# A change to a kernel

A Trainium2 kernel in raw Bass. Each change is traced through the code before it is run; then its result is given, and at the end why.

## The inputs

From the reference program:

~~~python
D_MODEL = 1024
BATCH = 1
SEQ = 256
DEPTH = 2
D_FF = 2816
FFN_RESID = 0.5
EPS = 1e-6
GM_WIDTH = 512
GM_GROUPS = 4
GM_GROUP_DIM = GM_WIDTH // GM_GROUPS
GM_CHUNK = 128
MLA_HEADS = 8
MLA_Q_RANK = 384
MLA_KV_RANK = 256
MLA_NOPE = 64
MLA_ROPE = 32
MLA_QK_DIM = MLA_NOPE + MLA_ROPE
MLA_V = 64
MLA_WIDTH = MLA_HEADS * MLA_V
ROPE_THETA = 10000.0
Q_BLOCK = 128
SSD_HEADS = 8
SSD_HEAD_DIM = 64
SSD_INNER = SSD_HEADS * SSD_HEAD_DIM
SSD_GROUPS = 2
SSD_STATE = 128
SSD_CONV = 4
SSD_CHUNK = 128
SSD_CONV_DIM = SSD_INNER + 2 * SSD_GROUPS * SSD_STATE
N_BRANCH = 3
BRANCH_WIDTH = 512
IN_WIDTHS = (2 * GM_WIDTH, MLA_Q_RANK, MLA_KV_RANK, MLA_ROPE, SSD_INNER, SSD_CONV_DIM, SSD_HEADS, N_BRANCH * D_MODEL)
IN_COLS = sum(IN_WIDTHS)
IN_OFFSETS = tuple(int(v) for v in np.cumsum(IN_WIDTHS)[:-1])
GRID_W = 64
CTX_LEN = 256
N_MIXERS = 4
MIX_RET, MIX_NAT, MIX_POOL, MIX_SWA = 0, 1, 2, 3
N_RET = len(range(MIX_RET, DEPTH, N_MIXERS))
NEG_INF = -1e30
ROPE_BASE = 10000.0
def setup_inputs(seed=0):
    out = dict(first_inputs(seed))
    for name, value in second_inputs(seed + 1).items():
        if name != "x":
            out[name + "_2"] = value
    return out
def setup_inputs(seed=0):
    import zlib
    import numpy as np
    out = dict(_drawn_inputs(seed))
    spreads = {}
    factors = {'gm_v_norm': 7.884,
     'mla_q_norm': 8.0,
     'mla_kv_norm': 6.185,
     'mla_q_gain': 8.0,
     'mla_k_gain': 8.0,
     'ssd_conv_b': 3.112,
     'b_mod_2': 6.347,
     'norm_g_2': 8.0,
     'ret_gn_g_2': 8.0,
     'nat_rpb_2': 64.0,
     'final_norm_g_2': 8.63}
    for name, (base, spread) in spreads.items():
        noise = np.random.default_rng([zlib.crc32(name.encode()), seed]).standard_normal(out[name].shape)
        drawn = base * np.exp(spread * noise) if base else spread * noise
        out[name] = jnp.asarray(drawn.astype(out[name].dtype))
    for name, factor in factors.items():
        out[name] = (out[name] * factor).astype(out[name].dtype)
    return out
~~~

## The kernel

This version passes the check below. Parts that the changes do not touch are left out, as marked.

~~~python
from contextlib import ExitStack
import concourse.bass as bass
from concourse import mybir
F32 = mybir.dt.float32
F32R = mybir.dt.float32r
I32 = mybir.dt.int32
ALU = mybir.AluOpType
ACT = mybir.ActivationFunctionType
AX = mybir.AxisListType.X
P = 128
D = 1024
KD = D // P
SEQ = 256
DEPTH = 2
DFF = 2816
KF = DFF // P
GROUPS = DFF // 256
# ... lines 18 to 27 left out
RINGS = {"all": ALL, "short": SHORT, "long": LONG, "turned": TURNED, "values": VALUES, "pairs": PAIRS, "downs": DOWNS,
         "turns": TURNS, "mods": MODS, "params": PARAMS}
NRAW = 3
NSPLIT = 4
SLAB = 2048
PART = SLAB // 2
GATES_OF = {("g1", 0): 0, ("g1", 1): 1}
BEHIND_DOWN = {("mx", 0), ("mx", 1), ("f1", 1), ("g1", 0), ("r",), ("g1", 1), ("n",), ("last",)}
def tile_order(name, T):
    return (2, 3, 0, 1) if name == ("g1", 0) else tuple(range(T // P))
PARTS = 9
MOD_PARTS = {("f1", 0): (0, 1), ("f2", 0): (2, 3), ("f1", 1): (4, 5), ("f2", 1): (6, 7),
             ("g1", 0): (8, 9, 10), ("g2", 0): (11, 12, 13), ("g1", 1): (14, 15, 16, 17)}
ROWS_ONLY = 14
# ... lines 42 to 48 stand in the diff
    0, 128, 256, 384, 512, 576, 592, 720)
R_COS, R_SIN, R_DIST, R_END = 0, 256, 512, 1024
TWO_PI = 6.283185307179586
TP1, TP2 = 6.28125, 0.0019350051879882812
TP3 = TWO_PI - TP1 - TP2
KINDS = {
# ... lines 55 to 57 left out
    "act": {"projection_kept": "xr z uv cq ckv xs btok q kv rqc rkc rv rg Y0 nq nk nv gate_rows",
            "columns_hi": "xv xh yh qkT pT rah", "gate_row": "grow", "parameters": "sincos lge alog scc_half scc", "mod_rows": "modrow",
            "lows_kept": "glow ulow", "probs": "pr npr", "probs_kept": "npT", "attended_hi": "yna", "scan": "cv dte expE expc st wexp", "squares": "ssa xn qkq"},
    "dve": {"parameters": "cols_copied angles lgx lg ctx_ready modc", "columns_hi": "xhv", "columns_lo": "xT yT ral rvl", "attended_lo": "yn",
# ... lines 62 to 64 left out
            "residual": "X X3 sgg nt Y Yg", "mean_square": "ms", "gate_cols": "gcol", "norm_cols": "aff wT", "sums_kept": "gsum usum"},
# ... lines 66 to 93 left out
    def inc(self, stage, *key, also=(), frees=None):
        name = f"{self.name}_{KIND.get((self.name, stage), stage)}"
        n = self.l.count[name] = self.l.count.get(name, 0) + 1
        for event in ((stage, *key), *also):
            self.l.events[event] = (name, n)
        if frees is not None:
            self.l.freed[frees] = (name, n)
        return self.l.sem(name), 1
    def at(self, *event):
        return self.l.value(event)
class Slabs:
    def __init__(self):
        self.items, self.index, self.parts, self.part_index = [], {}, [], {}
    def add(self, key, src, kt, n, by_columns=False):
# ... lines 108 to 110 left out
        else:
            per = max(1, PART // n)
# ... lines 113 to 119 left out
        self.halves, self.loads, self.steps, self.sums, self.rows, self.turns, self.columns = [], {}, {}, {}, {}, {}, {}
        for name, parts in MOD_PARTS.items():
# ... lines 122 to 137 left out
def plan(w):
# ... lines 139 to 141 left out
    def ffn(name, w_up, w_down):
        for g in range(GROUPS):
            for half, part in enumerate(("gate", "up")):
                s.add((name, part, g), rows(w_up, 0, KD, DFF * half + 256 * g, 256), KD, 256, by_columns=True)
        for n in range(2):
            for d in range(6):
                kt = min(4, KF - 4 * d)
                s.add((name, "down", n, d), rows(w_down, 4 * d, kt, 512 * n, 512), kt, 512)
# ... lines 150 to 152 left out
    for l in range(DEPTH):
# ... lines 154 to 167 left out
        def gate(br, n):
# ... lines 169 to 212 left out
def build(nc, w, consts, out, known):
    slabs = plan(w)
    mods = Modulation(slabs, w)
    with ExitStack() as ctx:
# ... lines 217 to 234 left out
        scc = place("scc", [P, KD, 2])
# ... lines 236 to 258 left out
        hh = arena("hh", [P, KF * 512], 0, F32R)
        hl = arena("hl", [P, KF * 512], 44 * KB, F32R)
        sg = arena("sg", [P, 2, 512], 88 * KB)
        us = arena("us", [P, 2, 512], 66 * KB)
        glow, ulow = arena("glow", [P, 512], 70 * KB), arena("ulow", [P, 512], 22 * KB)
        mraw = [arena(f"mraw{i}", [P, 2, D], (28 + 8 * i) * KB) for i in range(2)]
        macc = [arena(f"macc{i}", [P, 2, D], (72 + 8 * i) * KB) for i in range(2)]
# ... lines 266 to 336 left out
        mod_landed = [ctx.enter_context(nc.semaphore(f"mod{i}_landed")) for i in range(2)]
# ... lines 338 to 396 left out
        def _(sp):
            e = Signals(L, "sp")
            def slab_range(a, b):
                for s in range(a, b):
                    key, src, _, _, _ = slabs.items[s]
                    if s >= NRAW:
                        old, _, _, _, parts = slabs.items[s - NRAW]
                        sp.wait_ge(*e.at("hi", old, parts - 1))
                        sp.wait_ge(*e.at("lo", old, parts - 1))
# ... lines 406 to 410 left out
                    for q in mods.loads.get(s, ()):
                        name, n, part = mods.halves[q]
                        if q >= 2:
                            sp.wait_ge(*e.at("mod_read", q - 2))
                        if name not in (("f1", 0), ("f1", 1), ("g1", 0)) and n < 2:
                            sp.wait_ge(*e.at("turn", name, KD - 1))
                        sp.dma_start(mraw[q % 2][:, :, :], part).then_inc(mod_landed[q % 2], 16)
# ... lines 418 to 439 left out
        def _(pe):
# ... lines 441 to 476 left out
            def feature_major_arriving(key, T, units, xh, xl, norm, ring):
                w = {0: split_ready(key, 0)}
                held = [new(*u, ring=ring) for u in units]
                for k in range(KD):
                    pe.wait_ge(*e.at("xT", norm, k))
                    for mc in range(2):
# ... lines 483 to 489 left out
                        if k == KD - 1:
                            also = [("used", key, mc)]
# ... lines 492 to 556 left out
            def rows_by_tile(keys, name, ps, xh, xl, k0, total, ring="all", ahead_of_tile=lambda t: None):
                tiles = sorted(ps)
                for t in tiles:
# ... lines 560 to 563 left out
                    for key in keys:
                        for part in range(slabs.items[slabs.index[key]][4]):
# ... lines 566 to 574 left out
                            if k == total:
                                m.then_inc(*e.inc(*name, t, also=used))
# ... lines 577 to 603 left out
            def turn_y(name, src, chunks, T, ready, ring="all"):
                per = 512 // T
# ... lines 606 to 621 left out
            def ffn(name, T):
                turn_in(name, T, ("xn", name))
                L.units["pairs"] = 0
                if name == ("g1", 0):
                    L.units["all"] = 0
                for g in range(GROUPS):
                    for half, part in enumerate(("gate", "up")):
                        if g == 9 and half == 1 and name in GATES_OF:
                            gate_row(GATES_OF[name])
                        first = name if g + half == 0 else None
                        if T == 256:
                            feature_pairs((name, part, g), (part, name, g), first)
                        else:
                            feature_major((name, part, g), T, [(part, name, g, i) for i in range(2)], *xT[T], norm=first)
                        if name == ("f1", 0) and g + half == 0:
                            turn_parameters()
                        mod_sums(name, 2 * g + half, T)
                hv = (hh[:, 0:KF * T].rearrange("p (k t) -> p k t", t=T),
                      hl[:, 0:KF * T].rearrange("p (k t) -> p k t", t=T))
                ring = "downs" if T == 256 else "all"
                for n in range(2):
                    ps = dict.fromkeys(tiles_of(T))
                    k0 = 0
                    for d in range(6 if n == 0 else 4):
                        k0 = rows_by((name, "down", n, d), ("down", name, n), ps, *hv, k0, KF,
                                     hidden=(lambda k: (name, k // 2, T // 256 - 1)) if n == 0 else None, ring=ring)
                        mod_sums(name, 22 + 6 * n + d, T)
                rows_by_tile([(name, "down", 1, d) for d in (4, 5)], ("down", name, 1), ps, *hv, k0, KF, ring=ring)
# ... lines 650 to 659 left out
            def mixers(l):
# ... lines 661 to 667 left out
                def gate(br, n, step=-6):
# ... lines 669 to 748 left out
                for k in range(2):
                    wh, wl = split_ready(("kv", l), k)
                    for n, t in ps:
                        m = mm3(ps[n, t][:, :], ckTh[:, k, t * P:(t + 1) * P], ckTl[:, k, t * P:(t + 1) * P],
                                wh[:, 0, n * 512:(n + 1) * 512], wl[:, 0, n * 512:(n + 1) * 512], k == 0, k == 1)
                        if k == 1:
                            also = [("used", ("kv", l), 1)] if n + t == 2 else []
                            m.then_inc(*e.inc("kvp", l, n, t, also=also))
# ... lines 757 to 970 left out
            ffn(("g2", 1), 256)
        NEXT_T = {("mx", 0): 256, ("f1", 1): 256, ("mx", 1): 256, ("g1", 0): 256, ("r",): 512, ("g1", 1): 512,
                  ("n",): 512, ("last",): 256}
        FIRST = {(f, l): ((f, l), "gate", 0) for f in ("f1", "f2", "g1", "g2") for l in range(DEPTH)}
        FIRST |= {("mx", l): (("cq", l), 0) for l in range(DEPTH)}
        FIRST |= {("r",): ("rq", 0), ("n",): ("nq", 0)}
        idx = slabs.index
        def first_slab(until, name):
            if name in FIRST:
                until(slabs.part_index[FIRST[name], 1])
# ... lines 981 to 986 stand in the diff
            if n and d >= 4:
                ahead_of_tail(until, (name, "down", 1, 4))
            else:
                ahead(until, (name, "down", n, d))
        @block.scalar
        def _(act):
            e = Signals(L, "act")
            split = [0]
            def until(s):
                while split[0] <= min(s, len(slabs.parts) - 1):
                    i = split[0]
                    key, part = slabs.parts[i][0:2]
                    split[0] += 1
                    src, hi, _ = part_views(key, part)
                    act.wait_ge(*arrival(key))
                    if i >= NSPLIT:
                        act.wait_ge(*e.at("used", *slabs.parts[i - NSPLIT][0:2]))
                    nc.scalar.activation(hi, src, ACT.Copy).then_inc(*e.inc("hi", key, part))
# ... lines 1005 to 1053 left out
            def turned_y(name, chunks, T, dst, gain=None):
                per = 512 // T
                for u in range((chunks + per - 1) // per):
# ... lines 1057 to 1061 left out
                    else:
                        for j in range(min(per, chunks - u * per)):
                            c = u * per + j
                            m = A(dst[:, c, 0:T], unit("ty", name, u)[:, j * T:(j + 1) * T], ACT.Copy, scale=gain(c))
                            m.then_inc(*e.inc("yh", name, c))
            def mod_rows(name, at):
                if (name, at) in mods.rows:
                    c = mods.rows[name, at]
                    if name[0] == "f2":
                        act.wait_ge(*e.at("gvn", name[1], 1))
                    if name == ("g2", 0):
                        act.wait_ge(L.sem("gate_rows_written"), 16)
                    act.wait_ge(*e.at("modp", c))
                    if c:
                        act.wait_ge(*e.at("modtp", c - 1))
                    A(modrow[:, :], unit("modp", c)[:, :], ACT.Copy).then_inc(*e.inc("modrow", c, frees=("modp", c)))
            def low_half(dst, part, name, g, stage, summed):
                act.wait_ge(*e.at(part, name, g))
                if g:
# ... lines 1081 to 1094 stand in the diff
                        if (g * (T // 256) + i) >= 2:
                            g2, i2 = divmod(g * (T // 256) + i - 2, T // 256)
# ... lines 1097 to 1114 stand in the diff
                        act.wait_ge(*e.at("growp", l))
                        A(grow, unit("growp", l)[0:48, 0:P], ACT.Copy).then_inc(*e.inc("grow", l, frees=("growp", l)))
                for n in range(2):
                    for d in range(6):
                        down_ahead(until, name, n, d)
                        if 6 * n + d < 10:
                            mod_rows(name, 22 + 6 * n + d)
                        if n == 1 and d == 1:
                            first_squares(nxt, NEXT_T[nxt])
                            if nxt == ("g1", 0):
                                for half in range(2):
                                    squares(nxt, 3, half)
            def parameters(g):
                if g == 0:
                    act.wait_ge(*e.at("cols_copied", 2))
                    A(scc[:, :, 0], cols[:, 2, CC:CC + 8], ACT.Silu).then_inc(*e.inc("scc_half", 0))
                    A(scc[:, :, 1], cols[:, 2, CC + 8:CC + 16], ACT.Silu).then_inc(*e.inc("scc"))
                elif g == 3:
                    act.wait_ge(*e.at("angles"))
                    A(cs16[:, :, :, :], cs16[:, :, :, :], ACT.Sin).then_inc(*e.inc("sincos"))
                elif g == 4:
                    act.wait_ge(*e.at("lgx"))
                    A(lgs[:, 1, :], lgs[:, 1, :], ACT.Exp).then_inc(*e.inc("lge"))
                    act.wait_ge(L.sem("small_landed"), L.all_smalls())
                    A(dtb[:, 1, :, :], dtb[:, 1, :, :], ACT.Exp).then_inc(*e.inc("alog"))
# ... lines 1140 to 1143 left out
            def mixers(l):
# ... lines 1145 to 1153 left out
                for t in range(2):
                    act.wait_ge(*e.at("cqp", l, t))
                    A(cq[:, t, :], unit("cqp", l, t)[:, 0:384], ACT.Copy).then_inc(*e.inc("cq", l, t, frees=("cqp", l, t)))
                both("ckv")
                for t in range(2):
                    act.wait_ge(*e.at("ckvp", l, t))
                    A(ckv[:, t, :], unit("ckvp", l, t)[:, 0:296], ACT.Copy).then_inc(*e.inc("ckv", l, t, frees=("ckvp", l, t)))
                for i in range(4):
# ... lines 1162 to 1165 left out
                    A(xr[:, 2 * i:2 * i + 2, 3:259], unit("xbc", l, i)[:, :].rearrange("p (m t) -> p m t", m=2),
                             ACT.Copy).then_inc(*e.inc("xr", l, i, frees=("xbc", l, i)))
# ... lines 1168 to 1177 left out
                for t in range(2):
                    act.wait_ge(*e.at("zp", l, t))
                    A(z[:, t, :], unit("zp", l, t)[:, :], ACT.Silu).then_inc(*e.inc("z", l, t, frees=("zp", l, t)))
# ... lines 1181 to 1211 left out
                for t in range(2):
                    act.wait_ge(*e.at("xst", l, t))
                    A(xs[:, t, :], unit("xst", l, t)[:, :], ACT.Copy).then_inc(*e.inc("xs", l, t, frees=("xst", l, t)))
                act.wait_ge(*e.at("bt", l))
                A(btok[:, :, :], unit("bt", l)[:, 0:256].rearrange("p (g n) -> p g n", g=2), ACT.Copy).then_inc(*e.inc("btok", l, frees=("bt", l)))
# ... lines 1217 to 1223 left out
                def gate(br, n, step):
# ... lines 1225 to 1231 left out
                def head_turned(h):
                    act.wait_ge(*e.at("qkt", l, h))
                    A(qkT[h % 3][0:QK, :], unit("qkt", l, h)[0:QK, :], ACT.Copy).then_inc(*e.inc("qkT", l, h, frees=("qkt", l, h)))
                def attention(i, key, part):
                    if -1 <= i < HEADS - 1:
                        head_turned(i + 1)
                    if 1 <= i <= HEADS:
# ... lines 1239 to 1242 left out
                        A(pT[h % 2][:, :], unit("ptp", l, h)[:, 0:384], ACT.Copy).then_inc(*e.inc("pT", l, h, frees=("ptp", l, h)))
# ... lines 1244 to 1264 left out
                A(st[:, :], unit("stp", l)[:, :], ACT.Copy).then_inc(*e.inc("st", l, frees=("stp", l)))
# ... lines 1266 to 1287 left out
                def merged_turned(n):
                    for u in range(2 * n, 2 * n + 2):
                        act.wait_ge(*e.at("ty", ("m", l), u))
                        A(xT[256][0][:, 2 * u:2 * u + 2, :], unit("ty", ("m", l), u)[:, :]
                          .rearrange("p (j t) -> p j t", t=256), ACT.Copy).then_inc(*e.inc("yh", ("m", l), u))
# ... lines 1293 to 1319 left out
            def kept(part, dst, h):
                ahead(until, ("r" + part, h))
                for i in range(2):
# ... lines 1323 to 1325 left out
                    A(dst[:, i, 256:512], unit("r" + part + "p", h, i)[:, 256:512], ACT.Copy).then_inc(*e.inc("r" + part + "c", h, i))
            def turned_out(h):
                turned_y(("r", h), 4, 512, rY(h)[0], lambda c: col(1, GN + 4 * h + c))
            def first_rows(n):
                for t in range(4):
                    act.wait_ge(*e.at("rwp", 0, n, t))
                    A(stripe(Y, n, t), unit("rwp", 0, n, t)[:, :], ACT.Copy).then_inc(*e.inc("Y0", n, t, frees=("rwp", 0, n, t)))
            for h in range(4):
# ... lines 1334 to 1339 left out
                for t in range(4):
# ... lines 1341 to 1343 left out
                    A(rvh[:, t, :], unit("rvp", h, t)[:, :], ACT.Copy).then_inc(*e.inc("rv", h, t))
                for half in range(2):
                    ahead(until, (("rg", h), half))
                for t in range(4):
# ... lines 1348 to 1350 left out
                    A(rg[:, t, :], unit("rgp", h, t)[:, :], ACT.Silu).then_inc(*e.inc("rg", h, t, frees=("rgp", h, t)))
# ... lines 1352 to 1359 left out
                for u in range(3):
                    act.wait_ge(*e.at("ra", h, u))
                    A(rah[:, u, :], ra[:, u, :], ACT.Copy).then_inc(*e.inc("rah", h, u))
# ... lines 1363 to 1380 left out
            for j in range(4):
                ahead(until, ("nq", j))
                act.wait_ge(*e.at("nqp", j))
                for m in range(2):
                    A(nq[:, 2 * j + m, :].rearrange("p (a c) -> p a c", c=64), mirrored(unit("nqp", j)[:, 256 * m:256 * m + 256]),
                      ACT.Copy, scale=0.125).then_inc(*e.inc("nq", j, frees=("nqp", j)))
            for j in range(4):
                ahead(until, ("nk", j))
                for i in range(2):
                    act.wait_ge(*e.at("nkp", j, i))
                    A(nk[:, 2 * j + i, :], unit("nkp", j, i)[:, :], ACT.Copy).then_inc(*e.inc("nk", j, i, frees=("nkp", j, i)))
            xTh = xT[256][0]
            def step(i):
                if 3 <= i < 19:
# ... lines 1395 to 1397 left out
                    for s in range(2):
                        act.wait_ge(*e.at("nptp", i - 3, s))
                        A(npT[p % 2][:, s, :, t * P:(t + 1) * P], unit("nptp", i - 3, s)[:, :].rearrange("p (j q) -> p j q", q=P),
                          ACT.Copy).then_inc(*e.inc("npT", i - 3, s, frees=("nptp", i - 3, s)))
# ... lines 1402 to 1420 left out
            for n in range(2):
                for half in range(2):
                    ahead(until, (("nv", n), half))
                for t in range(4):
                    act.wait_ge(*e.at("nvp", n, t))
                    A(stripe(nv, n, t), unit("nvp", n, t)[:, :], ACT.Copy).then_inc(*e.inc("nv", n, t, frees=("nvp", n, t)))
# ... lines 1427 to 1437 left out
        def _(dve):
# ... lines 1439 to 1445 left out
            def until(s):
                while split[0] <= min(s, len(slabs.parts) - 1):
                    key, part = slabs.parts[split[0]][0:2]
                    split[0] += 1
                    src, hi, lo = part_views(key, part)
                    dve.wait_ge(*e.at("hi", key, part))
                    nc.vector.tensor_tensor(lo, src, hi.bitcast(F32), ALU.subtract).then_inc(*e.inc("lo", key, part))
            V = nc.vector
            TT, TS, STT = V.tensor_tensor, V.tensor_scalar, V.scalar_tensor_tensor
            def sumsq(dst, a, junk):
                return V.tensor_tensor_reduce(junk, a, a, 1.0, 0.0, ALU.mult, ALU.add, dst)
            def rstd_asked(name, src, n, width):
                TS(src, src, 1.0 / width, EPS, ALU.mult, ALU.add).then_inc(*e.inc("ms", name))
# ... lines 1459 to 1474 left out
            def context_squares():
                nm = ("g1", 0)
                dve.wait_ge(L.sem("ctx_landed"), 16)
                V.memset(small[:, 2:4], 0.0).then_inc(*e.inc("ctx_ready", also=[
# ... lines 1479 to 1511 left out
            def turned(name, T, gain, bias):
                xTh, xTl = xT[T]
                if bias:
                    def low(k):
                        dve.wait_ge(*e.at("xhv", name, k))
                        TT(tc(xTl, k), xn[:, 0:T // P, k * P:(k + 1) * P], tc(xTh, k).bitcast(F32), ALU.subtract)\
                            .then_inc(*e.inc("xT", name, k))
# ... lines 1519 to 1526 left out
                for k in range(KD):
                    dve.wait_ge(*e.at("xh", name, k))
                    STT(xTl[:, k, :], unit("turn", name, k)[:, 0:256], gain(k, 0), xTh[:, k, :].bitcast(F32),
                        ALU.mult, ALU.subtract).then_inc(*e.inc("xT", name, k, frees=("turn", name, k)))
            def turned_y(name, chunks, T, dsth, dstl, gain=None):
                per = 512 // T
                for u in range((chunks + per - 1) // per):
                    dve.wait_ge(*e.at("ty", name, u))
                    ps = unit("ty", name, u)
                    if gain is None:
                        dve.wait_ge(*e.at("yh", name, u))
                        m = TT(dstl[:, u * per:(u + 1) * per, 0:T], ps[:, :].rearrange("p (j t) -> p j t", t=T),
                               dsth[:, u * per:(u + 1) * per, 0:T].bitcast(F32), ALU.subtract)
                        m.then_inc(*e.inc("yT", name, u, frees=("ty", name, u)))
                    else:
                        n = min(per, chunks - u * per)
                        dve.wait_ge(*e.at("yh", name, u * per + n - 1))
                        for j in range(n):
                            c = u * per + j
# ... lines 1546 to 1551 stand in the diff
                    if c + k == 0:
                        dve.wait_ge(*e.at("scc"))
                    if k:
                        dve.wait_ge(*e.at("mod_step", c, k - 1))
                    elif c >= 2:
                        dve.wait_ge(*e.at("modp", c - 2))
                    for who in whos_of(c):
# ... lines 1559 to 1564 stand in the diff
                    dve.wait_ge(*e.at("modtp", c))
                    ps = unit("modtp", c)[:, :].rearrange("p (j h w r) -> p h j w r", j=4, h=2, w=2)
                    for half in range(2):
                        o = KD * part + 4 * half
                        bm = cols[:, 2 + l, BM + o:BM + o + 4].unsqueeze(2).to_broadcast([P, 4, 2])
                        m = TT(modc[:, l, o:o + 4, :], ps[:, half, :, :, 0], bm, ALU.add)
                    m.then_inc(*e.inc("modc", c, frees=("modtp", c)))
            def affine(name, l, j):
# ... lines 1573 to 1575 left out
                m = STT(aff[:, :, :], modc[:, l, (j * 3 + 1) * 8:(j * 3 + 2) * 8, :], 1.0, g, ALU.add, ALU.mult)
                m.then_inc(*e.inc("aff", name))
                dve.wait_ge(*e.at("aff", name))
            def gate_columns(l):
                dve.wait_ge(*e.at("modc", PARTS * l + 8))
                for j in range(3):
                    for who in range(2):
                        m = TS(gcol[:, 16 * j + 8 * who:16 * j + 8 * who + 8],
                               modc[:, l, (j * 3 + 2) * 8:(j * 3 + 3) * 8, who], 1.0 if j == 1 else 0.5, None, ALU.mult)
                m.then_inc(*e.inc("gcol", l))
            def summed(dst, low, part, name, g, kept, stage):
                dve.wait_ge(*e.at(kept, name, g))
                if stage == "usum" and g >= 2:
                    dve.wait_ge(*e.at("hidden", name, g - 2, 0))
# ... lines 1590 to 1608 stand in the diff
                        dve.wait_ge(*e.at("up", name, g, i))
                        TT(sg[:, b, :], sg[:, b, :], unit("up", name, g, i)[:, :], ALU.mult).then_inc(*e.inc("ht", name, g, i, frees=("up", name, g, i)))
                    if T == 512 and name in MOD_PARTS and g == 7:
                        dve.wait_ge(*e.at("modp", MOD_PARTS[name][-1]))
                    for i in range(per):
                        b = (g * per + i) % 2
# ... lines 1615 to 1621 stand in the diff
                        gate_columns(GATES_OF[name])
                def rows(t, n=1):
                    dve.wait_ge(*e.at("down", name, n, t))
                    ps = unit("down", name, n, t)
                    if not whos:
                        STT(stripe(X, n, t), ps[:, :], 0.5, stripe(X, n, t), ALU.mult, ALU.add)\
                            .then_inc(*e.inc("X", nxt, t, n, frees=("down", name, n, t)))
                    else:
                        dve.wait_ge(*e.at("gb", name))
                        TT(sg[:, t % 2, :], ps[:, :], stripe(gb, n, t // 2), ALU.mult)\
                            .then_inc(*e.inc("sgg", name, n, t, frees=("down", name, n, t)))
                        dve.wait_ge(*e.at("sgg", name, n, t))
                        TT(stripe(X, n, t), sg[:, t % 2, :], stripe(X, n, t), ALU.add)\
                            .then_inc(*e.inc("X", nxt, t, n))
# ... lines 1636 to 1647 left out
            def columns(i):
                dve.wait_ge(*e.at("cols", i))
                also = [("aff", (n, l)) for n in ("f1", "mx", "f2") for l in range(DEPTH)] if i == 0 else []
                V.tensor_copy(cols[:, i, 0:ROWS[i]], unit("cols", i)[:, 0:ROWS[i]])\
                    .then_inc(*e.inc("cols_copied", i, also=also, frees=("cols", i)))
            def angles(t):
# ... lines 1654 to 1664 left out
                TS(a, a, 3.1415925, -3.1415925, ALU.min, ALU.max).then_inc(*e.inc("angles"))
# ... lines 1666 to 1675 left out
            def parameters(g):
                if g == 0:
                    for i in range(1, 4):
                        columns(i)
                elif g == 1:
                    dve.wait_ge(L.sem("small_landed"), L.all_smalls())
                    link(V.tensor_copy(bsum[:, 4:6], bsum[:, 0:2].bitcast(I32)))
                    angles(0)
                elif g == 2:
                    angles(1)
                elif g == 3:
                    d = lgs[:, 0, :]
                    link(TS(lgs[:, 1, :], d, -1.0, None, ALU.mult))
                    TT(lgs[:, 1, :], lgs[:, 1, :], d, ALU.min).then_inc(*e.inc("lgx"))
                elif g == 5:
                    d = lgs[:, 0, :]
                    dve.wait_ge(*e.at("lge"))
                    q = log1p(lgs[:, 1, :], lgs[:, 5, :], lgs[:, 6, :], lgs[:, 7, :])
                    link(TS(d, d, 0.0, None, ALU.min))
                    link(STT(lgs[:, 2, :], q, -2.0, d, ALU.mult, ALU.add))
                    link(TS(lgs[:, 3, :], lgs[:, 2, :], 256.0, None, ALU.mult))
                    TS(lgs[:, 4, :], lgs[:, 2, :], -1.0, None, ALU.mult).then_inc(*e.inc("lg"))
                    dve.wait_ge(*e.at("lg"))
                    dve.wait_ge(*e.at("alog"))
                    link(TS(dtb[:, 1, :, :], dtb[:, 1, :, :], -1.0, None, ALU.mult))
# ... lines 1701 to 1706 left out
            def mixers(l, rows):
# ... lines 1708 to 1714 left out
                def rank_norm(name, a, n, s):
# ... lines 1716 to 1719 left out
                    for t in range(2):
                        TS(a[:, t, 0:n], a[:, t, 0:n], small[:, s + 2 + t:s + 3 + t], None, ALU.mult).then_inc(*e.inc(name + "n", l, t))
# ... lines 1722 to 1775 left out
                def gate_values():
# ... lines 1777 to 1781 left out
                    for t in range(2):
                        STT(gv[:, t, :], gv[:, t, :], small[:, 50 + t:51 + t], vgain[:, :], ALU.mult, ALU.mult).then_inc(*e.inc("gvn", l, t))
# ... lines 1784 to 1796 left out
                def merge(br, n):
                    for t in range(2):
# ... lines 1799 to 1804 left out
                        else:
# ... lines 1806 to 1808 left out
                            TT(stripe(merged, n, t), tmp[:, t, :], stripe(merged, n, t), ALU.add)\
                                .then_inc(*e.inc("merged", l, br, n, t, also=[("mg", l, n, t)] if br == 2 else []))
# ... lines 1811 to 1813 left out
                def scan_differences(c):
# ... lines 1815 to 1823 left out
                    TT(small[:, 104:112], csc[:, 8:16], csc[:, 0:8], ALU.subtract).then_inc(*e.inc("dec", l, c))
                    for h2 in range(2):
                        dve.wait_ge(*e.at("csb", l, c, h2))
                    for h2 in range(2):
# ... lines 1828 to 1830 left out
                        m.then_inc(*e.inc("diff_half", l, c, h2, also=[("diff", l, c)], frees=("csb", l, c, h2)))
# ... lines 1832 to 1866 left out
                def attention(i, key, part):
                    if 0 <= i < HEADS:
# ... lines 1869 to 1876 left out
                        TS(small[:, o + 2:o + 4], small[:, o:o + 2], -QK ** -0.5, None, ALU.mult).then_inc(*e.inc("nmax", l, h))
                    if i < HEADS + 1:
                        after(key, part)
                    if 2 <= i < HEADS + 2:
# ... lines 1881 to 1886 left out
                        m.then_inc(*e.inc("yb_head", l, h, also=[("yb", l, 0), ("yb", l, 1)], frees=("op", l, h)))
# ... lines 1888 to 1894 left out
                def gate(br, n, step, between=lambda part: None):
# ... lines 1896 to 1997 left out
            V.memset(small[:, 0:8], 0.0).then_inc(*e.inc("X", ("f1", 0), 0, 0, also=[
                ("X", ("f1", 0), t, n) for t in range(2) for n in range(2)]))
            dve.wait_ge(*e.at("X", ("f1", 0), 0, 0))
# ... lines 2001 to 2023 left out
            def rotated(part, dst, h):
# ... lines 2025 to 2037 left out
                m.then_inc(*e.inc("rope", h, part, also=[("rqk", h)], frees=("r" + part + "p", h, 0)))
# ... lines 2039 to 2046 left out
            def weights(h):
# ... lines 2048 to 2051 left out
                for u in range(3):
# ... lines 2053 to 2055 left out
                    STT(ra[:, u, :].rearrange("p (a i) -> p a i", a=2), ps, 1.0 / 16, wv, ALU.mult, ALU.mult).then_inc(*e.inc("ra", h, u, frees=("rap", h, u)))
                for u in range(3):
                    dve.wait_ge(*e.at("rah", h, u))
                    TT(ral[:, u, :], ra[:, u, :], rah[:, u, :].bitcast(F32), ALU.subtract).then_inc(*e.inc("ral", h, u))
            def normalised(h):
                for t in range(5):
                    if t < 4:
# ... lines 2063 to 2066 left out
                        TS(small[:, o + 7:o + 8], small[:, o + 7:o + 8], EPS, None, ALU.add).then_inc(*e.inc("ms", ("ro", h, t)))
# ... lines 2068 to 2141 left out
            def step(i):
                if i < 16:
# ... lines 2144 to 2155 left out
                    TS(small[:, o + 2:o + 4], small[:, o + 8:o + 10], -1.0, None, ALU.mult).then_inc(*e.inc("nnm", i))
                if 1 <= i < 17:
# ... lines 2158 to 2161 left out
                    for s in range(2):
                        a = npr[(i - 1) % 4][:, s, :]
                        TS(a, a, small[:, o + 6 + s:o + 7 + s], None, ALU.mult).then_inc(*e.inc("nps", i - 1, s))
# ... lines 2165 to 2184 left out
            def rows(t, n=1):
                dve.wait_ge(*e.at("nwp", n, t))
                dve.wait_ge(*e.at("gb", ("n",)))
                if n or t:
                    dve.wait_ge(*e.at("X", ("g2", 1), (t + 1) % 2, n if t else 0))
                TT(nt[:, :], unit("nwp", n, t)[:, :], stripe(gbn, n, 0), ALU.mult).then_inc(*e.inc("nt", n, t, frees=("nwp", n, t)))
                dve.wait_ge(*e.at("nt", n, t))
                TT(stripe(X, n, t), stripe(X, n, t), nt[:, :], ALU.add).then_inc(*e.inc("X", ("g2", 1), t, n))
            until(slabs.part_index[(("nw", 1), 1), 1])
            for t in range(2):
                rows(t, 0)
            first_squares(("g2", 1), 256)
            rows = block_two_ffn("g2", 1, 2, 256, (0,), ("last",), rows)
# ... lines 2198 to 2202 left out
                TT(fo[:, t, :], xn[:, t, :], fg[:, :], ALU.mult).then_inc(*e.inc("out_row", t))
        @block.gpsimd
        def _(pool):
            e = Signals(L, "pool")
            minus_half = bsum[:, 8:9]
# ... lines 2208 to 2225 stand in the diff
                    nc.gpsimd.tensor_tensor(small[:, 8 + t:9 + t], small[:, t:t + 1], minus_half, ALU.pow)\
                        .then_inc(*e.inc("rstd", name, t))
            def small_loads():
                n = 0
                def first(dst, src):
# ... lines 2231 to 2243 left out
            def gate(name, dst, l, j, whos, free):
                pool.wait_ge(*e.at(*free))
                pool.wait_ge(L.sem("gate_rows_written"), 16 * (l + 1))
                for who in range(whos):
                    pool.dma_start(dst[:, who, :], wide_row(gate_rows[l, j, who], D)).then_inc(L.sem("gate_landed"), 16)
# ... lines 2249 to 2254 left out
            for l in range(DEPTH):
# ... lines 2256 to 2263 left out
                pool.wait_ge(*e.at("modtp", MOD_PARTS["f1", l][-1]))
# ... lines 2265 to 2274 left out
                rstd(("qk", l, 0), small[:, 240:256], small[:, 224:240], 16)
                rstd(("gv", l), small[:, 50:52], small[:, 48:50], 2)
                rstd(("qk", l, 1), small[:, 240:256], small[:, 224:240], 16)
                for c in range(2):
# ... lines 2279 to 2293 stand in the diff
            pool.dma_start(rcst[:, :], consts["rcst"]).then_inc(L.sem("rcst_landed"), 16)
            for h in range(4):
                if h == 3:
                    gate(("r",), gbm, 0, 1, 2, ("ra", 3, 2))
# ... lines 2298 to 2303 left out
                nc.gpsimd.tensor_tensor(y, y, stripe(gbm, n, t // 2), ALU.mult).then_inc(*e.inc("Yg", 2, n, t))
                pool.wait_ge(*e.at("Yg", 2, n, t))
                nc.gpsimd.tensor_tensor(x, x, y, ALU.add).then_inc(*e.inc("X3", "r", t, n))
            pool.wait_ge(*e.at("gb", ("r",)))
            for n in range(2):
# ... lines 2309 to 2318 stand in the diff
            rpb = w["nat_rpb_2"]
            after = [("nqp", 3), ("nkp", 1, 1), ("nkp", 3, 1), ("nvp", 0, 3)]
            for q4 in range(4):
                pool.wait_ge(*e.at(*after[q4]))
                for r in range(2):
# ... lines 2324 to 2332 left out
            gate(("n",), gbn, 1, 1, 1, ("nvp", 0, 3))
            norm(("g2", 1), 256)
# ... lines 2335 to 2391 left out
~~~

## The check

Each version is built for the chip and then run in the instruction-level simulator with its race detector on. The run must end, and the outputs must be finite and agree with the reference within bounds. A version can fail by a data race, a semaphore race, a deadlock, NaN or inf, wrong values, a read of memory that it has not written, or a refusal by the build. The simulator fills memory that was never written with NaN and refuses most reads of bytes that still belong to an earlier tile.

## Change 1, to the kernel above

~~~diff
--- before.py
+++ after.py
@@ -42,7 +42,7 @@
 def mod_point(name, n, i):
     if name[0][0] == "g":
         return 1 + i // 2 if n == 3 else 1 + 3 * i // 8
-    return 6 + 4 * i // 3 if name == ("f1", 0) else 1 + 5 * i // 3
+    return 3 + 2 * i if i < 9 else 11 + i
 def whos_of(c):
     return range(1 if c >= ROWS_ONLY else 2)
 C_IDENT, C_U, C_CAUSAL, C_ONES, C_NAT, C_FREQ, C_FLIP, C_END = (
@@ -981,6 +981,9 @@
         def ahead(until, key):
             parts = slabs.items[idx[key]][4]
             until(slabs.part_index[key, parts - 1] + NSPLIT - 1)
+        def behind(until, key):
+            parts = slabs.items[idx[key]][4]
+            until(slabs.part_index[key, parts - 1] + NSPLIT)
         def ahead_of_tail(until, key):
             until(slabs.part_index[key, 0] + NSPLIT - 1)
         def down_ahead(until, name, n, d):
@@ -1081,14 +1084,31 @@
                     act.wait_ge(*e.at(summed, name, g - 1))
                 A(dst.rearrange("p (m t) -> p m t", m=2), halves_of(part, name, g)[1], ACT.Copy).then_inc(*e.inc(stage, name, g))
                 L.freed[(part, name, g, 1)] = L.events[(stage, name, g)]
+            def short_hidden(name):
+                def high(g):
+                    act.wait_ge(*e.at("ht", name, g, 0))
+                    A(hh[:, g * 512:g * 512 + 512], us[:, g % 2, :], ACT.Copy).then_inc(*e.inc("hhi", name, g, 0))
+                for g in range(GROUPS):
+                    ahead(until, (name, "gate", g))
+                    if g:
+                        high(g - 1)
+                    mod_rows(name, 2 * g)
+                    low_half(glow, "gate", name, g, "glow", "gsum")
+                    behind(until, (name, "gate", g))
+                    if name == ("f1", 0):
+                        parameters(g)
+                    ahead(until, (name, "up", g))
+                    act.wait_ge(*e.at("gsum", name, g))
+                    A(sg[:, g % 2, :], sg[:, g % 2, :], ACT.Silu).then_inc(*e.inc("sg", name, g, 0))
+                    mod_rows(name, 2 * g + 1)
+                    low_half(ulow, "up", name, g, "ulow", "usum")
+                    behind(until, (name, "up", g))
+                high(GROUPS - 1)
             def ffn(name, T, nxt):
-                for g in range(GROUPS):
-                    if T == 256:
-                        ahead(until, (name, "gate", g))
-                        low_half(glow, "gate", name, g, "glow", "gsum")
-                        act.wait_ge(*e.at("gsum", name, g))
-                        A(sg[:, g % 2, :], sg[:, g % 2, :], ACT.Silu).then_inc(*e.inc("sg", name, g, 0))
-                    for i in range(T // 256 if T == 512 else 0):
+                if T == 256:
+                    short_hidden(name)
+                for g in range(GROUPS if T == 512 else 0):
+                    for i in range(2):
                         ahead(until, (name, "gate", g))
                         act.wait_ge(*e.at("gate", name, g, i))
                         b = (g * (T // 256) + i) % 2
@@ -1097,18 +1117,14 @@
                             act.wait_ge(*e.at("hidden", name, g2, i2))
                         A(sg[:, b, :], unit("gate", name, g, i)[:, :], ACT.Silu).then_inc(*e.inc("sg", name, g, i, frees=("gate", name, g, i)))
                     mod_rows(name, 2 * g)
-                    if name == ("f1", 0):
-                        parameters(g)
                     ahead(until, (name, "up", g))
-                    if T == 256:
-                        low_half(ulow, "up", name, g, "ulow", "usum")
                     for i in range(T // 256):
                         b = (g * (T // 256) + i) % 2
                         o = (g * (T // 256) + i) * 512
                         act.wait_ge(*e.at("ht", name, g, i))
-                        if T == 512 and name in MOD_PARTS and g == 7 and i == 0:
+                        if name in MOD_PARTS and g == 7 and i == 0:
                             act.wait_ge(*e.at("mod_step", MOD_PARTS[name][-1], KD - 1))
-                        A(hh[:, o:o + 512], (sg if T == 512 else us)[:, b, :], ACT.Copy).then_inc(*e.inc("hhi", name, g, i))
+                        A(hh[:, o:o + 512], sg[:, b, :], ACT.Copy).then_inc(*e.inc("hhi", name, g, i))
                     mod_rows(name, 2 * g + 1)
                     if g == 9 and name in GATES_OF:
                         l = GATES_OF[name]
@@ -1546,6 +1562,21 @@
                             m = STT(dstl[:, c, 0:T], ps[:, j * T:(j + 1) * T], gain(c),
                                     dsth[:, c, 0:T].bitcast(F32), ALU.mult, ALU.subtract)
                             m.then_inc(*e.inc("yT", name, c, frees=("ty", name, u) if j == n - 1 else None))
+            def mod_half(name, at, who):
+                for c, k, q in mods.steps.get((name, at), ()):
+                    dve.wait_ge(mod_landed[q % 2], 16 * (q // 2 + 1))
+                    if c + k == 0:
+                        dve.wait_ge(*e.at("scc"))
+                    if k:
+                        dve.wait_ge(*e.at("mod_step", c, k - 1))
+                    elif c >= 2:
+                        dve.wait_ge(*e.at("modp", c - 2))
+                    a, wk, s = macc[c % 2][:, who, :], mraw[q % 2][:, k % 2, :], scc[:, k, who:who + 1]
+                    m = STT(a, wk, s, a, ALU.mult, ALU.add) if k else TS(a, wk, s, None, ALU.mult)
+                    if who:
+                        m.then_inc(*e.inc("mod_step", c, k, also=[("mod_read", q)] if k % 2 else []))
+                if who:
+                    mod_columns(name, at)
             def mod_steps(name, at):
                 for c, k, q in mods.steps.get((name, at), ()):
                     dve.wait_ge(mod_landed[q % 2], 16 * (q // 2 + 1))
@@ -1559,6 +1590,8 @@
                         a, wk, s = macc[c % 2][:, who, :], mraw[q % 2][:, k % 2, :], scc[:, k, who:who + 1]
                         m = STT(a, wk, s, a, ALU.mult, ALU.add) if k else TS(a, wk, s, None, ALU.mult)
                     m.then_inc(*e.inc("mod_step", c, k, also=[("mod_read", q)] if k % 2 else []))
+                mod_columns(name, at)
+            def mod_columns(name, at):
                 if (name, at) in mods.columns:
                     c = mods.columns[name, at]
                     l, part = divmod(c, PARTS)
@@ -1590,19 +1623,37 @@
                 TT(dst.rearrange("p (m t) -> p m t", m=2), halves_of(part, name, g)[0],
                    low.rearrange("p (m t) -> p m t", m=2), ALU.add).then_inc(*e.inc(stage, name, g))
                 L.freed[(part, name, g, 0)] = L.events[(stage, name, g)]
-            def ffn(name, T, l=0, j=0, whos=(), nxt=None):
-                per = T // 256
+            def short_hidden(name):
+                def low(g):
+                    dve.wait_ge(*e.at("hhi", name, g, 0))
+                    o = g * 512
+                    TT(hl[:, o:o + 512], us[:, g % 2, :], hh[:, o:o + 512].bitcast(F32), ALU.subtract)\
+                        .then_inc(*e.inc("hidden", name, g, 0))
                 for g in range(GROUPS):
                     ahead(until, (name, "gate", g))
                     if name == ("f1", 0):
                         parameters(g)
+                    mod_half(name, 2 * g, 0)
+                    if g:
+                        low(g - 1)
+                    summed(sg[:, g % 2, :], glow, "gate", name, g, "glow", "gsum")
+                    behind(until, (name, "gate", g))
+                    mod_half(name, 2 * g, 1)
+                    ahead(until, (name, "up", g))
+                    mod_half(name, 2 * g + 1, 0)
+                    summed(us[:, g % 2, :], ulow, "up", name, g, "ulow", "usum")
+                    behind(until, (name, "up", g))
+                    mod_half(name, 2 * g + 1, 1)
+                low(GROUPS - 1)
+            def ffn(name, T, l=0, j=0, whos=(), nxt=None):
+                per = T // 256
+                if T == 256:
+                    short_hidden(name)
+                for g in range(GROUPS if T == 512 else 0):
+                    ahead(until, (name, "gate", g))
                     mod_steps(name, 2 * g)
-                    if T == 256:
-                        summed(sg[:, g % 2, :], glow, "gate", name, g, "glow", "gsum")
                     ahead(until, (name, "up", g))
-                    if T == 256:
-                        summed(us[:, g % 2, :], ulow, "up", name, g, "ulow", "usum")
-                    for i in range(per if T == 512 else 0):
+                    for i in range(per):
                         b = (g * per + i) % 2
                         o = (g * per + i) * 512
                         dve.wait_ge(*e.at("sg", name, g, i))
@@ -1615,7 +1666,7 @@
                         o = (g * per + i) * 512
                         dve.wait_ge(*e.at("ht", name, g, i))
                         dve.wait_ge(*e.at("hhi", name, g, i))
-                        TT(hl[:, o:o + 512], (sg if T == 512 else us)[:, b, :], hh[:, o:o + 512].bitcast(F32), ALU.subtract)\
+                        TT(hl[:, o:o + 512], sg[:, b, :], hh[:, o:o + 512].bitcast(F32), ALU.subtract)\
                             .then_inc(*e.inc("hidden", name, g, i))
                     mod_steps(name, 2 * g + 1)
                     if g == 8 and name in GATES_OF:
@@ -2208,18 +2259,12 @@
             def rstd(name, dst, src, n):
                 pool.wait_ge(*e.at("ms", name))
                 nc.gpsimd.tensor_tensor(dst, src, minus_half.to_broadcast([P, n]), ALU.pow).then_inc(*e.inc("rstd", name))
-            def mod_steps(name, at):
-                pass
             def products(name):
                 for g in range(GROUPS):
-                    mod_steps(name, 2 * g)
                     pool.wait_ge(*e.at("sg", name, g, 0))
                     pool.wait_ge(*e.at("usum", name, g))
                     nc.gpsimd.tensor_tensor(us[:, g % 2, :], us[:, g % 2, :], sg[:, g % 2, :], ALU.mult)\
                         .then_inc(*e.inc("ht", name, g, 0))
-                    mod_steps(name, 2 * g + 1)
-                for at in range(22, 34):
-                    mod_steps(name, at)
             def norm(name, T):
                 for t in tile_order(name, T):
                     pool.wait_ge(*e.at("ms", name, t))
@@ -2279,15 +2324,11 @@
                     rstd(("yc", l, c), small[:, 218:220], small[:, 216:218], 2)
                 norm(("f2", l), 256)
                 products(("f2", l))
-            def steps(name):
-                for at in range(34):
-                    mod_steps(name, at)
             def gate_rows_out(l):
                 pool.wait_ge(*e.at("grow", l))
                 pool.dma_start(gate_rows[l].rearrange("j w (k p) -> (j w k) p", p=P), grow[:, :])\
                     .then_inc(L.sem("gate_rows_written"), 16)
             norm(("g1", 0), 512)
-            steps(("g1", 0))
             gate_rows_out(0)
             gate(("g1", 0), gb, 0, 0, 2, ("up", ("g1", 0), GROUPS - 1, 1))
             norm(("r",), 512)
@@ -2309,10 +2350,8 @@
                 for t in range(4):
                     three_heads(t, n)
             norm(("g2", 0), 512)
-            steps(("g2", 0))
             gate(("g2", 0), gb, 0, 2, 2, ("up", ("g2", 0), GROUPS - 1, 1))
             norm(("g1", 1), 512)
-            steps(("g1", 1))
             gate_rows_out(1)
             gate(("g1", 1), gb, 1, 0, 2, ("up", ("g1", 1), GROUPS - 1, 1))
             norm(("n",), 512)
~~~

### Trace

1. The hunks, in order.
- `mod_point`: the schedule index for f1/f2 mod steps becomes `3 + 2 * i if i < 9 else 11 + i`; it touches mraw, macc and the mod steps.
- `behind`: a new split helper, one part further than `ahead`.
- ACT `short_hidden`: takes over the T == 256 hidden loop; touches glow, ulow, sg, us, hh, and the split order.
- ACT `ffn`: the loop is kept for T == 512 only.
- DVE `mod_half`, `mod_columns`: mod steps split by `who`.
- DVE `short_hidden`: `low(g-1)` is delayed by one group; touches us, hl, sg.
- DVE `ffn`: T == 512 only.
- Pool: `mod_steps` and `steps` removed; they were `pass`.

2. Pool removal. `mod_steps` was `pass`, and `steps` only called it. No instruction, wait or signal disappears. Names `steps` in the printed pool lines are all deleted. Closed.

3. us lifetime. us slot g%2 is written by DVE `summed(us…)` at g, multiplied by Pool (`ht` g), read by ACT `high(g)` and by DVE `low(g)`. The next write of that slot is `summed` at g+2, which waits `if stage == "usum" and g >= 2: dve.wait_ge(*e.at("hidden", name, g - 2, 0))`. `low(g-2)` was issued in DVE trip g-1, before it. `hidden` g-2 follows `hhi` g-2, which is ACT's read, and `hhi` follows `ht`. Closed by that line.

4. sg lifetime. sg slot g%2 is written by `summed` gsum at g, overwritten by Silu, read by Pool. The rewrite is at g+2. Does something order Pool's read of sg at g before DVE's write at g+2? DVE trip g+1 runs `low(g)`, which waits `hhi` g, which waits `ht` g; that is before trip g+2. Even tighter: DVE at g+2 runs `low(g+1)` first. Closed by `dve.wait_ge(*e.at("hhi", name, g, 0))`.

5. glow and ulow. ACT `low_half(glow…)` at g waits `gsum` g-1 by `if g: act.wait_ge(*e.at(summed, name, g - 1))`. ulow waits `usum` g-1 likewise. Both helpers are untouched. The glow buffer at 70 KB and ulow at 22 KB are shared arena bytes; us spans 66–70 KB, macc begins at 72 KB, mraw at 28 KB, to 44 KB. hh covers 0 to 22*512*4 bytes for T=512, and 11*512*4 = 22 KB for T=256. hl at 44 KB ends at 66 KB. No overlap in T=256. Closed.

6. Deadlock in the hidden pipeline. Trip g:
ACT: splits gate; high(g-1) waits ht(g-1); mod_rows; low_half glow g; behind; Silu waits gsum g; low_half ulow g.
DVE: splits gate; mod half; low(g-1) waits hhi(g-1); summed gsum g waits glow g; then usum g waits ulow g.
Pool: ht g waits sg g and usum g.
For g=1: ht(0) needs sg(0) and usum(0), both from trip 0 and issued before. hhi(0) follows, low(0), glow(1), gsum(1), Silu, ulow(1), usum(1). Acyclic. At the end `high(10)` needs ht 10, and DVE `low(10)` needs hhi 10; both after usum 10. Closed for this chain; the splits remain.

7. Splits with `behind`. ACT `until(s)` for part i waits `arrival` and `used` of part i-NSPLIT = i-4. `ahead(key)` splits up to last+3, so its latest used wait is last-1 of key. `behind` splits up to last+4, waiting for `used` of key's last part, i.e. PE has finished reading gate g. At that point ACT has already issued low_half glow g, which itself waits `gate` g from the PE. So PE completes gate g independently of the new split? PE's gate g needs its own hi/lo parts, done by `ahead` on both engines: DVE runs `ahead` before summed. gate parts per slab: KD=8, n=256, `per = PART // n` = 4, so 2 parts with by_columns perhaps different. Either way NSPLIT slots suffice. Closed for PE.

8. DVE's side of `behind`. It waits `hi` of part last+4. ACT's `behind` for gate g stands after low_half glow g. DVE's stands after summed g, which needs glow g. ACT does not need gsum g before `behind`. No cycle. For up g: ACT's `behind` follows ulow g, DVE's follows usum g. Closed.

9. Does any PSUM ring cycle result? PE's feature_pairs for up g+1 reuses a "pairs" slot freed by `("gate", name, g, 0/1)` events: gsum (half 0) and glow (half 1). Those are issued by DVE and ACT in trip g without waiting on later PE work, except through `ahead(gate g)`, which needs `used` of last-1. That is a part of gate g itself, or earlier. With `ahead(up, g)`, ACT waits for `used` up to up's last-1, before Silu g. gsum g was issued on DVE before its `ahead(up)`. glow g is earlier on ACT. So PE in up g needs a slot freed by an earlier pair; if the ring held one slot only, gsum g and glow g would free it without up. Closed.

10. `used` of last-1 of up g before ulow g: ring slots for up g were freed by trip g-1's ulow/usum at worst. Both are before. Closed.

11. Slab loads. SP loads slab s after `hi`/`lo` of slab s-3. `behind` on gate g splits into gate/up g+... With 2 parts per slab, last+4 is two slabs ahead, part 1. Its arrival needs slab s+2 loaded, which needs slab s-1 split on both. That is done. Mod loads interleave in SP's queue: `for q in mods.loads.get(s, ())` waits `mod_read` q-2, so a stalled mod load blocks later weight slabs. This depends on where loads sit relative to steps, and on `mod_point`.

12. `mod_point` counts. MOD_PARTS f1 has two parts, each 8 k: 16 steps, with loads of two k each, so halves of 4 per part and 8 in all. If i indexes steps 0..15: points 3,5,…,19 for i<9 and 20..26 for i = 9..15. Old f1: 6..26; old f2: 1..26. The last is 26 = 22+4, same as before: 6 + 20 = 26, and 1 + 25 = 26. Thus modp, turn, columns follow as before after 26. Steps at 20,21 and 22..26 are one each; every point distinct, so at most one step per point. Closed on range.

13. At points ≥ 22, `mod_steps` runs in down trips from unprinted DVE code. `mod_half` covers 0..21 with both who values. At 2g: 2g+1: points 3..19 are odd, so halves at `2 * g + 1`; 20 and 21 at g=10. All covered. The signal is given when `who` is 1. Closed.

14. `whos_of(c)` gives only who 0 for c >= 14; f1/f2 parts are 0..7, so both run. `mod_half` k=0 with who 0 waits for scc if c+k == 0. scc comes from ACT `parameters(0)` in trip 0, waiting `cols_copied` 2 from DVE `parameters(0)`, issued in trip 0 before. First step point 3 is g=1, so scc is long since requested. ACT's `parameters(0)` stands after `behind` gate 0, before Silu. Closed.

15. macc and mod ordering across halves. who 0 and who 1 write different rows macc[:, who, :]. who 0 at k waits `mod_step` c,k-1, signalled after who 1 at k-1; queue strictness on DVE covers the earlier who 0? The signal of who 1 arrives at completion; VectorE is strict FIFO, and who 0 precedes it by other signalled instructions, such as `usum`. Old code had the same pair unsignalled-then-signalled. who 0 and who 1 reading mraw: `mod_read` follows who 1, later than who 0. Closed by `if who: m.then_inc(...)`.

16. Event registration. `e.inc` registers at emission, `e.at` looks up an event and `known` resolves counts over passes. Renamed semaphores group by KIND; DVE "hidden" order among the same name is still increasing by g. A wait of value n requires DVE's in-order signals. In `high` then `low_half`, hhi and glow have ACT names in increasing order. Closed.

17. Does ACT's parameters(g) order deadlock with DVE's? ACT g=3 waits `angles` from DVE parameters(2), trip 2. ACT g=4 waits `lgx` from DVE trip 3. DVE g=5 waits `lge`, `alog` from ACT trip 4. DVE trip 5 starts before ACT g=5 needs. ACT parameters(0) waits `cols_copied` 2, DVE trip 0 at the start after `ahead(gate 0)`. DVE columns wait `cols` from PE `turn_parameters`, after gate 0. With `ahead(gate 0)` on ACT before, PE can compute gate 0. ACT's glow 0 and `behind` precede parameters(0); DVE needs nothing from them before columns. PE `turn_parameters` comes after gate 0, independent of glow unless rings are short. But PE's `used` for gate 0 precedes it. Closed.

18. ACT `mod_rows` waits `modp` c from PE, whose `mod_sums` waits the last mod_step. mod_rows at 2g precedes glow g; at 2g the row point c could need DVE's steps. Part 0 ends at step 7, point 17 (g=8, second half of up). If sums fall at 17 on the PE, it waits `mod_step` 0,7, which DVE now issues as who 1 after `behind(up 8)` and after usum 8. PE at point 17 is `mod_sums(name, 17, T)` after up 8 matmuls, so usum 8 is reachable. ACT mod_rows(17) stands before ulow 8: it would wait modp, whose steps need DVE usum 8, which needs ulow 8. That would cycle if rows land at the same point 17.

19. Where rows land is in the left-out lines of Modulation (122 to 137). In the old ACT trip, `mod_rows(2g+1)` stood after ulow and the us copy, while DVE steps at 2g+1 came after usum; the order tolerated equal points. Whether sums and rows sit at point+1 or later decides it. If rows fall at 18 (g=9): mod_rows(18) precedes glow 9; DVE's half-17 is before glow 9; modp at PE point 17 or 18. If the PE sums at 18, that is after gate 9, reachable through splits already made by `ahead(gate 9)`, on DVE too. No cycle then. In the new order `mod_rows` was placed before low_half, which suits rows placed after sums. Even a one-point offset is safe.

20. mod load waits: `mod_read` q-2, after step k odd, who 1, for i < 9 at 2g+1, following `behind(up g)`. `behind(up g)` needs slab two ahead loaded. If load q sits in SP's queue ahead of that slab, a cycle appears. Steps for q-2 end e.g. at point 5 (q=0); load q=2 serves steps i=4,5 at 11,13. Its need at 11 is six points after point 5, less the lead. The lead rule is in left-out lines; a load placed near point 7 or earlier would matter. `behind` at point 5 needs slab index 7 of the ffn. If the load goes before slab ≤ 7 it hangs. The slower spacing (i<9 by 2) leaves more points between the last step of q-2 and the need than 5/3.

21. Weighing. Buffers, PSUM frees and pipeline order close on printed lines. The riskiest access is DVE `summed(us)` two groups after Pool and ACT read the slot, closed by the wait on `hidden` g-2. The remaining risk is a hang through mod_rows or mod loads, resting on unprinted placement. The forecast is a pass, with deadlock the next likeliest outcome.

Verdict before the run: it passes the check (chance of passing: 69 in 100).

### Result

The version passed the check. It also gave the right result on a Trainium2 chip.

## Why change 1 passed

A near version deadlocked:

~~~text
DeadlockException: Deadlock detected!
simulate(): machine quiescent with 35 timeline(s) still parked — deadlock:
  core 0 I-20140: parked on SemWait { wait: SyncWait { sync_type: semaphore, id: 157, ant_name: Some("pool_ht"), wait_mode: sem_ge_imm, wait_value: Some(11), wait_reg: None }, receive_overhead_ns: 8 }
  core 0 I-2461: parked on SemWait { wait: SyncWait { sync_type: semaphore, id: 109, ant_name: Some("dve_lo"), wait_mode: sem_ge_imm, wait_value: Some(48), wait_reg: None }, receive_overhead_ns: 29 }
[cut]
~~~

From that version to this one:

~~~diff
--- before.py
+++ after.py
@@ -43,5 +43,5 @@
     if name[0][0] == "g":
         return 1 + i // 2 if n == 3 else 1 + 3 * i // 8
-    return 4 + 2 * i if i < 9 else 21 + 5 * (i - 9) // 6
+    return 3 + 2 * i if i < 9 else 11 + i
 def whos_of(c):
     return range(1 if c >= ROWS_ONLY else 2)
@@ -2260,16 +2260,10 @@
                 pool.wait_ge(*e.at("ms", name))
                 nc.gpsimd.tensor_tensor(dst, src, minus_half.to_broadcast([P, n]), ALU.pow).then_inc(*e.inc("rstd", name))
-            def mod_steps(name, at):
-                pass
             def products(name):
                 for g in range(GROUPS):
-                    mod_steps(name, 2 * g)
                     pool.wait_ge(*e.at("sg", name, g, 0))
                     pool.wait_ge(*e.at("usum", name, g))
                     nc.gpsimd.tensor_tensor(us[:, g % 2, :], us[:, g % 2, :], sg[:, g % 2, :], ALU.mult)\
                         .then_inc(*e.inc("ht", name, g, 0))
-                    mod_steps(name, 2 * g + 1)
-                for at in range(22, 34):
-                    mod_steps(name, at)
             def norm(name, T):
                 for t in tile_order(name, T):
@@ -2331,7 +2325,4 @@
                 norm(("f2", l), 256)
                 products(("f2", l))
-            def steps(name):
-                for at in range(34):
-                    mod_steps(name, at)
             def gate_rows_out(l):
                 pool.wait_ge(*e.at("grow", l))
@@ -2339,5 +2330,4 @@
                     .then_inc(L.sem("gate_rows_written"), 16)
             norm(("g1", 0), 512)
-            steps(("g1", 0))
             gate_rows_out(0)
             gate(("g1", 0), gb, 0, 0, 2, ("up", ("g1", 0), GROUPS - 1, 1))
@@ -2361,8 +2351,6 @@
                     three_heads(t, n)
             norm(("g2", 0), 512)
-            steps(("g2", 0))
             gate(("g2", 0), gb, 0, 2, 2, ("up", ("g2", 0), GROUPS - 1, 1))
             norm(("g1", 1), 512)
-            steps(("g1", 1))
             gate_rows_out(1)
             gate(("g1", 1), gb, 1, 0, 2, ("up", ("g1", 1), GROUPS - 1, 1))
~~~

The easiest place to break is the split of each modulation step in `mod_half`. Its who = 0 pass waits `dve.wait_ge(*e.at("mod_step", c, k - 1))`, yet `mod_step` is incremented only under `if who:`, in a later call on the same queue. Two consecutive steps of one part at one point would make DVE wait for its own later instruction. The code sets this rule.

The line that keeps it right is `return 3 + 2 * i if i < 9 else 11 + i`. It gives 3, 5, …, 19, then 20, 21, …, 26: sixteen distinct points.

The near version's `21 + 5 * (i - 9) // 6` gives 21 for both i = 9 and i = 10. With eight steps a part, these are k = 1 and k = 2 of the second part. In `mod_half(name, 2 * g + 1, 0)` at g = 10 the second step waits for the first, whose increment stands after `summed(us...)`. So `usum` 10 never comes, and Pool's eleventh `ht` never comes either. That fits the wait for `pool_ht` at 11, likely ACT's `high(GROUPS - 1)` in f1 of layer 0. The `dve_lo` wait at 48 is likely a waiter on later DVE splits. The message names no `mod_step` wait in the part printed. The Pool deletions are inert.

The trace in hindsight. The forecast was right. Step 12 decided it: "every point distinct, so at most one step per point", and the recount agrees. It used this only as a range check, though. Step 15 quoted the wait on `mod_step` c,k-1 and the late signal without joining them to step 12, so the real hazard was met in fact but not named. Step 21 ranked the `us` slot as the riskiest access instead.

One detail of step 12 is wrong: "Old f1: 6..26" holds only for layer 0, since the old line gave ("f1", 1) `1 + 5 * i // 3`, which is 1..26.

Steps 10, 19 and 20 rested on left-out lines (rings, row placement, load placement), and step 16 on a reading of `known`. The pass settles the doubts of steps 18 to 20 about a hang through `mod_rows` or mod loads: this version has neither.

To carry over. When a loop of dependent steps is split into two passes and the signal is left to the second pass, list the steps scheduled at each point: two consecutive ones in the same call make the first pass wait for its own later instruction.
